# A change to a kernel

A Trainium2 kernel in raw Bass. Each change is traced through the code before it is run; then its result is given, and at the end why.

## The inputs

From the reference program:

~~~python
D_MODEL = 1024
BATCH = 1
SEQ = 512
DEPTH = 2
HEAD_DIM = 64
BLOCK = 128
DIFF_HEADS = 6
DIFF_QK_DIM = HEAD_DIM // 2
DIFF_V_DIM = HEAD_DIM
DIFF_WIDTH = DIFF_HEADS * DIFF_V_DIM
GMLP_GROUPS = 4
GMLP_GROUP_DIM = 64
GMLP_WIDTH = GMLP_GROUPS * GMLP_GROUP_DIM
CHUNK = 128
SWA_HEADS = 6
SWA_KV_HEADS = 2
SWA_GROUP = SWA_HEADS // SWA_KV_HEADS
SWA_WIDTH = SWA_HEADS * HEAD_DIM
WINDOW = 128
MIX_WIDTH = DIFF_WIDTH + GMLP_WIDTH + SWA_WIDTH
IN_SIZES = (DIFF_HEADS * 2 * DIFF_QK_DIM, DIFF_HEADS * 2 * DIFF_QK_DIM, DIFF_WIDTH,
            GMLP_WIDTH, GMLP_WIDTH,
            SWA_WIDTH, SWA_KV_HEADS * HEAD_DIM, SWA_KV_HEADS * HEAD_DIM)
IN_WIDTH = 384 + 384 + 384 + 256 + 256 + 384 + 128 + 128
D_FF = ((-(-8 * D_MODEL // 3) + 255) // 256) * 256
PLE_DIM = 256
N_ATTN_HEADS = DIFF_HEADS + SWA_HEADS
ALIBI_MAX_EXP = 8.0
EPS = 1e-6
NEG_INF = -1e30
RET_HEADS = 4
RET_DK = 128
RET_DV = 128
RET_CHUNK = 128
RET_THETA = 10000.0
DIL_HEADS = 8
DIL_DH = 64
def setup_inputs(seed=0):
    out = dict(first_inputs(seed))
    for name, value in second_inputs(seed + 1).items():
        if name != "x":
            out[name + "_2"] = value
    return out
def setup_inputs(seed=0):
    import zlib
    import numpy as np
    out = dict(_drawn_inputs(seed))
    spreads = {}
    factors = {'lam_q2': 6.723,
     'gmlp_ln_b': 4.587,
     'swa_sinks': 5.18,
     'g_ple_gate': 3.877,
     'ffn_pre_norm_2': 4.539,
     'gla_b_a_2': 5.654,
     'ffn_post_norm_2': 4.741}
    for name, (base, spread) in spreads.items():
        noise = np.random.default_rng([zlib.crc32(name.encode()), seed]).standard_normal(out[name].shape)
        drawn = base * np.exp(spread * noise) if base else spread * noise
        out[name] = __import__('jax').numpy.asarray(drawn.astype(out[name].dtype))
    for name, factor in factors.items():
        out[name] = (out[name] * factor).astype(out[name].dtype)
    return out
~~~

## The kernel

This version passes the check below. Parts that the changes do not touch are left out, as marked.

~~~python
import math
from contextlib import ExitStack
import numpy as np
import concourse.bass as bass
from concourse import mybir
F32 = mybir.dt.float32
F32R = mybir.dt.float32r
I32 = mybir.dt.int32
ACT = mybir.ActivationFunctionType
ALU = mybir.AluOpType
AX = mybir.AxisListType
P = 128
D = 1024
S = 512
KT = D // P
TB = S // P
EPS = 1e-6
NEG = -1e30
FT = 2816 // P
# ... lines 20 to 26 stand in the diff
DIFF_H, SWA_H, DIL_H, RET_H, GLA_H = 6, 6, 8, 4, 4
GLA_CHUNK = 64
GLA_DV = 256
AQ, AK, AV, BU, BV, CQ, CK, CV = 0, 3, 6, 9, 11, 13, 16, 17
# ... lines 31 to 50 left out
def linears():
    out = []
    for l in range(LAYERS):
        out += [(f"a_in{l}", 18, 18, 16 if l else 8), (f"a_out{l}", 8, 0, 9), (f"a_ffn_in{l}", PLAIN, PLAIN + PAIRS_ST, 16),
# ... lines 55 to 63 left out
        self.n, self.u0, self.w0, self.e0, self.m0, self.moving = n, u0, w0, e0, m0, moving
# ... lines 65 to 74 left out
    at, n = {}, 0
# ... lines 76 to 82 left out
        at[name] = n
# ... lines 84 to 89 left out
def program(nc, x_in, p_in, weights, cols_in, gmlp_in, dist_in, ident_in, rotary_in,
# ... lines 91 to 93 left out
    with ExitStack() as ctx:
# ... lines 95 to 98 left out
        at = {}
# ... lines 100 to 108 left out
        w_raw = sb("w_raw", [P, RING, UNIT])
# ... lines 110 to 158 left out
        unit_done, half_done = sem("unit_done"), sem("half_done")
        mv_free, mixed_free, mix_in_free = sem("mv_free"), sem("mixed_free"), sem("mix_in_free")
        out_done, last_out = sem("out_done"), sem("last_out")
        bank_free = sem("bank_free")
# ... lines 163 to 171 left out
        silu_done, hidden_ready = sem("silu_done"), sem("hidden_ready")
# ... lines 173 to 205 left out
        st_loaded = [[sem(f"st_{row}_loaded{i}") for row in ("gate", "up")] for i in range(2)]
        st_sum, st_hi, st_lo = sem("st_sum"), sem("st_hi"), sem("st_lo")
# ... lines 208 to 212 left out
        def unit_loop(eng, n, body, tail=0):
# ... lines 214 to 235 left out
        def state(n, h):
            tile, c0 = (n - 1) // 2, (n - 1) % 2 * GLA_DV
# ... lines 238 to 413 left out
        FFN = {n: FT * i for i, n in enumerate(("a_ffn_in0", "a_ffn_in1", "b_pre_in0", "b_post_in0", "b_pre_in1",
# ... lines 415 to 417 left out
        class Pairs:
            def __init__(self, name):
                L, i = lin[name], ffn_no(name)
# ... lines 421 to 430 stand in the diff
                def homes(y, big, scr):
                    ys = [wide(y[:, 2 * j:2 * j + 2, :]) for j in range(1, 4)]
                    tail = [wide(big[:, FT + 2 * j:FT + 2 * j + 2, :]) for j in range(3)]
                    return {B11: ys[0], T3: ys[1], T1: ys[2], B21: tail[0], B22: tail[1], T2: tail[2],
                            T4: wide(scr[:, 6:8, :])}
                self.full, self.low = homes(y, big, scr), homes(y_r, big_r, scr_r)
                tabs = [tab_r[:, 1024 * j:1024 * (j + 1)].rearrange("p (a c) -> p a c", c=S // 2) for j in range(2)]
                pair = lambda t: t.rearrange("p (s a) (b c) -> p s (a b) c", s=2, c=S // 2)
                self.normal = [pair(y[:, 2:6, :]), pair(big[:, FT:FT + 4, :])]
# ... lines 440 to 446 stand in the diff
                return self.block(w_hi, form, n)
            def lo(self, form, n=1):
                return self.block(w_lo, form, n)
# ... lines 450 to 456 stand in the diff
                return banks[5 if p % 2 else 7]
        def pair_loop(eng, first, last, body):
# ... lines 459 to 464 stand in the diff
        def hidden_slot(name):
            return 0 if name[0] == "a" else 4
        Z_AT = {(4, 1): (0, 1), (5, 0): (2, 3)}
# ... lines 468 to 481 left out
        def _(sp):
            def load(u, slot):
                return sp.dma_start(w_raw[:, slot, :], weights[bass.ds(u, 1), :, :].rearrange("u p n -> p (u n)"))
            sp.dma_start(cols[:, :], cols_in).then_inc(cols_loaded, 16)
            for u in range(RING):
                load(u, u).then_inc(w_loaded[u], 16)
                for k in ((0,), (1,), (2, 3), (4, 5, 6, 7))[u]:
                    sp.dma_start(x[:, k, :], x_in[:, k, :]).then_inc(x_loaded[k], 16)
# ... lines 490 to 496 stand in the diff
                        sp.wait_ge(st_sum, after.sum0 + 4 * (p + 1))
                    load(w0 + c, c % RING).then_inc(w_loaded[c % RING], 16)
                c0 += RING if after else 0
                turns = (c1 - c0) // RING
                if turns:
                    with sp.Fori(0, turns) as t:
                        for j in range(RING):
                            sp.wait_ge(w_lo_ready, t * RING + c0 - RING + j + 1)
                            load(t * RING + w0 + c0 + j, (c0 + j) % RING).then_inc(w_loaded[(c0 + j) % RING], 16)
                for c in range(c0 + turns * RING, c1):
                    sp.wait_ge(w_lo_ready, c - RING + 1)
                    load(w0 + c, c % RING).then_inc(w_loaded[c % RING], 16)
# ... lines 509 to 515 stand in the diff
                    load_row(0, p, 0)
                    load_row(0, p, 1)
                def body(t, p):
                    if p == 2:
                        sp.wait_ge(st_lo, st.lo0 + 5)
                    else:
                        sp.wait_ge(st_sum, t * 8 + st.sum0 + 4 * (p - 1))
                    load_row(t, p, 0)
                    sp.wait_ge(st_lo, t * 14 + st.lo0 + 7 * (p - 1) + (4 if p == 2 else 2))
# ... lines 525 to 533 stand in the diff
                before = Pairs(after) if after else None
                plain(c0, L.u0 + PLAIN, L.w0 - L.u0, before)
                pairs(name)
                c0, after = L.u0 + PLAIN, name
            plain(c0, UNITS, lin[after].w0 - lin[after].u0 + 2 * FT - PLAIN, Pairs(after))
            for half in range(2):
                for k in range(0, KT, 2):
                    sp.wait_ge(y_ready, KT * half + k + 2)
                    sp.dma_start(y_out[:, k:k + 2, HALF[half]], y[:, k:k + 2, HALF[half]]).then_inc(out_stored, 16)
            sp.wait_ge(out_stored, 16 * KT)
        @block.gpsimd
        def _(pool):
            def split(u, slot, pieces=1):
                pool.wait_ge(w_hi_ready, u + 1)
                for i in range(pieces):
                    at = slice(i * UNIT // pieces, (i + 1) * UNIT // pieces)
                    last = nc.gpsimd.tensor_tensor(w_lo[:, slot, at], w_raw[:, slot, at],
                                                   w_hi[:, slot, at].bitcast(F32), ALU.subtract)
# ... lines 552 to 600 left out
            def gmlp_rows(l, step):
                pool.wait_ge(gnorm_ready, TB * (l + 1))
                row, op = (tab[:, 256:512], ALU.add) if step else (tab[:, 0:256], ALU.mult)
# ... lines 604 to 613 left out
            def rotate(s):
                i, m = s - 4, B_TILES[s]
                pool.wait_ge(bank_free, lin["b_mix_in0"].e0 + s + 1)
# ... lines 617 to 738 left out
        def _(act):
            chain = Chain(act, act_chain)
            def weight_hi(slot, loads):
                act.wait_ge(w_loaded[slot], loads)
                nc.scalar.activation(w_hi[:, slot, :], w_raw[:, slot, :], ACT.Copy).then_inc(w_hi_ready, 1)
            def after_unit(L, t, s):
                act.wait_ge(unit_done, t * RING + L.u0 + s + 1)
# ... lines 746 to 758 left out
            def take_e(l, n):
                up = lin[f"a_ple_up{l}"]
                if n % 4 == 3:
                    act.wait_ge(unit_done, up.u0 + n // 4 + 1)
# ... lines 763 to 858 left out
            def ffn_in(name):
                L, st = lin[name], Pairs(name)
                def silu(s):
                    act.wait_ge(bank_free, L.e0 + s + 1)
                    ring = (s // 2) % 2
                    nc.scalar.activation(s1[:, ring, :], g1[:, ring, :], ACT.Silu).then_inc(silu_done, 1)
                def form_high(form):
                    order = (B11, T1, T2, T3, B22, B21, T4)
                    act.wait_ge(form_sum, st.form0 + order.index(form) + 1)
                    nc.scalar.activation(st.high[form], st.full[form], ACT.Copy).then_inc(form_hi, 1)
# ... lines 869 to 875 stand in the diff
                    high(form, st.sum(form), more)
                def product_done(t, p, n):
                    act.wait_ge(st_prod, t * 14 + st.prod0 + 7 * p + n)
                def fifth_copy(t, p):
                    product_done(t, p, 2)
                    if p >= 2:
                        act.wait_ge(st_u, t * 2 + st.u_0 + p - 1)
# ... lines 883 to 886 left out
                                         ACT.Copy).then_inc(st_copy, 1)
                def down_cast(i):
                    act.wait_ge(hidden_ready, FFN[name] + i + 1)
                    nc.scalar.activation(mvh[:, hidden_slot(name) + i, :], big[:, i, :], ACT.Copy).then_inc(mv_hi, 1)
# ... lines 891 to 899 stand in the diff
                    nc.scalar.activation(parted[:, p % 2, 0:S // 2], st.chain_bank(p)[:, 0:S // 2],
                                         ACT.Copy).then_inc(st_copy, 1)
                    if p == 0:
                        form_high(T3)
# ... lines 904 to 907 left out
                    if q < PAIRS_ST:
# ... lines 909 to 913 left out
                    if q < PAIRS_ST:
# ... lines 915 to 919 left out
                    raw_high(t, p, A22, 1, 1, 1 if q < PAIRS_ST else 3)
                    if p:
                        sixth_copy(t, p)
                    if q < PAIRS_ST:
# ... lines 924 to 932 left out
                    if q < PAIRS_ST:
                        sum_high(t, q, S4)
                    if q == PAIRS_ST - 1:
                        act.wait_ge(mv_free, st.i + 1)
                        down_cast(0)
                        down_cast(1)
# ... lines 939 to 945 stand in the diff
                    if s == 4:
                        form_high(B11)
# ... lines 948 to 960 stand in the diff
                act.wait_ge(unit_done, L.u0 + PLAIN)
                form_high(B21)
                form_high(B22)
                period(0, 0)
                period(0, 1)
                pair_loop(act, 2, PAIRS_ST - 2, period)
                period(0, PAIRS_ST - 2)
                period(0, PAIRS_ST - 1)
            def down_high(in_name, i):
                c, st = lin[in_name].u0 + PLAIN + i, Pairs(in_name)
                act.wait_ge(st_prod, st.prod0 + 7 * (PAIRS_ST - 1) + (5, 7, 7, 10)[i])
                weight_hi(c % RING, 16 * (c // RING + 1))
            def ffn_out(name, in_name, tail=0):
                L, f0, slot0 = lin[name], FFN[in_name], hidden_slot(name)
                def cast(t, s):
                    act.wait_ge(hidden_ready, t * RING + f0 + s + 1)
                    src = big[:, bass.ds(t * RING + s, 1), :].rearrange("p a b -> p (a b)")
                    nc.scalar.activation(mvh[:, slot0 + s % 4, :], src, ACT.Copy).then_inc(mv_hi, 1)
# ... lines 979 to 990 left out
                def body(t, s):
                    after_unit(L, t, s)
                    cast(t, s + 4)
# ... lines 994 to 996 left out
            def window_high(l, b):
                act.wait_ge(a_pv, 7 * l + 3 + b + 1)
                if b == 0:
                    act.wait_ge(unit_done, lin[f"a_in{l}"].u0 + 18)
# ... lines 1001 to 1128 left out
            def silus(L, tiles, unit=None):
                act.wait_ge(bank_free, L.e0 + (tiles[-1] if unit is None else unit) + 1)
                for m in tiles:
                    nc.scalar.activation(big[:, m, :], big[:, m, :], ACT.Silu).then_inc(mixer_gates, 1)
            def beside_gla(at):
# ... lines 1134 to 1152 left out
                if at in NORM_AT:
                    h = NORM_AT[at]
                    act.wait_ge(gla_shift, h + 1)
                    for b in range(TB):
                        i = slice(4 * h + b, 4 * h + b + 1)
                        c0 = b % 2 * GLA_DV
# ... lines 1159 to 1191 left out
            for l in range(LAYERS):
# ... lines 1193 to 1208 left out
                def out_taken(i):
# ... lines 1210 to 1212 left out
                    else:
                        act.wait_ge(unit_done, L.u0 + k + 1)
# ... lines 1215 to 1228 left out
                for n in range(8):
                    if n < 7:
                        act.wait_ge(out_done, 7 * ffn_no(f"a_ffn_out{l}") + n + 1)
                    else:
                        act.wait_ge(unit_done, lin[f"a_ffn_out{l}"].u0 + FT)
# ... lines 1234 to 1246 left out
                def z_taken(i):
                    k, half = GATE_ITEMS[i]
                    act.wait_ge(bank_free, L.e0 + i + 1)
# ... lines 1250 to 1284 left out
        def _(dve):
# ... lines 1286 to 1342 left out
            def low_weights(u):
                slot = u % RING
# ... lines 1345 to 1355 left out
            def enter_halves(name, gain, norm, update, beside):
                L = lin[name]
                low_weights(L.u0 + 1)
                def low(k, half):
                    at = part(half)
                    dve.wait_ge(mv_hi, L.m0 + KT * half + k + 1)
                    nc.vector.scalar_tensor_tensor(out=mvl[:, k, at], in0=x[:, k, at], scalar=col(gain, k),
                                                   in1=mvh[:, k, at].bitcast(F32), op0=ALU.mult,
                                                   op1=ALU.subtract).then_inc(mv_lo, 1)
# ... lines 1365 to 1375 left out
            def add_down(name):
                def update(k):
                    if k < 7:
                        dve.wait_ge(out_done, 7 * ffn_no(name) + k + 1)
                    else:
                        dve.wait_ge(unit_done, lin[name].u0 + FT)
# ... lines 1382 to 1384 left out
            def add_mix(l):
                L = lin[f"b_mix_out{l}"]
                def update(k):
                    dve.wait_ge(unit_done, L.u0 + k + 1)
# ... lines 1389 to 1391 left out
            def enter_mixed(l):
                L, gain, mixed = lin[f"b_post_in{l}"], f"b_post{l}", add_mix(l)
                def low(k):
                    dve.wait_ge(mv_hi, L.m0 + k + 1)
                    nc.vector.scalar_tensor_tensor(out=mvl[:, k, :], in0=x[:, k, :], scalar=col(gain, k),
                                                   in1=mvh[:, k, :].bitcast(F32), op0=ALU.mult,
                                                   op1=ALU.subtract).then_inc(mv_lo, 1)
# ... lines 1399 to 1405 left out
            def ffn_in(name):
                L, f0, st = lin[name], FFN[name], Pairs(name)
                def unit(s):
                    ring = (s // 2) % 2
                    dve.wait_ge(unit_done, L.u0 + s + 1)
                    dst = (g1 if s % 2 == 0 else u1)[:, ring, :]
                    nc.vector.tensor_tensor(dst, banks[LIN[s % 4]][:, :], rstd_b[:, :], ALU.mult).then_inc(bank_free, 1)
                    if s % 2:
                        dve.wait_ge(silu_done, f0 + s // 2 + 1)
                        dve.wait_ge(bank_free, L.e0 + s + 1)
                        nc.vector.tensor_tensor(big[:, s // 2, :], s1[:, ring, :], u1[:, ring, :],
                                                ALU.mult).then_inc(hidden_ready, 1)
# ... lines 1418 to 1428 left out
                def form_low(form):
                    order = (B11, T1, T2, B21, B22, T3, T4)
                    dve.wait_ge(form_hi, st.form0 + order.index(form) + 1)
                    nc.vector.tensor_tensor(st.low[form], st.full[form], st.high[form].bitcast(F32),
                                            ALU.subtract).then_inc(form_lo, 1)
                def low(form, src, more, n=1):
                    nc.vector.tensor_tensor(st.lo(form, n), src, st.hi(form, n).bitcast(F32),
                                            ALU.subtract).then_inc(st_lo, more)
                def high_ready(t, q, n):
                    dve.wait_ge(st_hi, t * 14 + st.hi0 + 7 * q + n)
                def summed(t, q, form, a, b):
                    nc.vector.tensor_tensor(st.sum(form), a, b, ALU.add).then_inc(st_sum, 1)
                def sum_ready(t, q, n):
                    dve.wait_ge(st_sum, t * 8 + st.sum0 + 4 * q + n)
# ... lines 1443 to 1449 stand in the diff
                    summed(t, q, S2, st.sum(S1), st.raw(q, 0, 0))
                def fourth_sum(t, q):
                    sum_ready(t, q, 2)
                    summed(t, q, S4, st.sum(S2), st.raw(q, 0, 1))
                def third_sum(t, q):
                    summed(t, q, S3, st.raw(q, 0, 0), st.raw(q, 1, 0))
                def hidden(t, p):
                    product_done(t, p + 1, 3)
                    dve.wait_ge(silu_done, t * 2 + st.f0 + p + 1)
                    dve.wait_ge(st_u, t * 2 + st.u_0 + p + 1)
                    dst = big[:, bass.ds(t * 2 + PLAIN // 2 + p, 1), :].rearrange("p a b -> p (a b)")
                    nc.vector.scalar_tensor_tensor(out=dst, in0=st.chain_bank(p)[:, :], scalar=-1.0,
                                                   in1=g1[:, p % 2, :], op0=ALU.mult,
                                                   op1=ALU.mult).then_inc(hidden_ready, 1)
# ... lines 1464 to 1473 left out
                def period(t, p):
                    q = p + 1
                    more = q < PAIRS_ST
                    if more:
                        high_ready(t, q, 2)
                        low(A11, st.raw(q, 0, 0), 1)
# ... lines 1480 to 1508 left out
                    dve.wait_ge(st_copy, t * 6 + st.copy0 + 3 * p + 3)
# ... lines 1510 to 1515 left out
                    if more:
                        third_sum(t, q)
                        high_ready(t, q, 7)
                        low(S2, st.sum(S2, 2), 2, 2)
                def tail():
                    for s in range(4):
                        unit(s)
                    for k in range(KT):
                        normal(k)
                        if k == 1:
                            unit(4)
                    full = st.full
                    dve.wait_ge(dve_chain, chain.n)
                    nc.vector.tensor_tensor(full[T1], full[B11], full[T3], ALU.subtract).then_inc(form_sum, 1)
                    unit(5)
                    dve.wait_ge(form_sum, st.form0 + 2)
                    nc.vector.scalar_tensor_tensor(out=full[T2], in0=full[T1], scalar=-1.0, in1=full[B22], op0=ALU.mult,
                                                   op1=ALU.subtract).then_inc(form_sum, 1)
                    nc.vector.tensor_tensor(full[T3], full[B22], full[T3], ALU.subtract).then_inc(form_sum, 3)
                    dve.wait_ge(form_sum, st.form0 + 3)
                    nc.vector.scalar_tensor_tensor(out=full[T4], in0=full[T2], scalar=-1.0, in1=full[B21], op0=ALU.mult,
# ... lines 1537 to 1563 stand in the diff
                    period(0, 1)
                    pair_loop(dve, 2, PAIRS_ST - 2, period)
                    period(0, PAIRS_ST - 2)
                    period(0, PAIRS_ST - 1)
                    hidden(0, PAIRS_ST - 1)
                tail()
            def ffn_out(name):
                L, slot0 = lin[name], hidden_slot(name)
                def body(t, s):
                    dve.wait_ge(mv_hi, t * RING + L.m0 + s + 1)
                    src = big[:, bass.ds(t * RING + s, 1), :].rearrange("p a b -> p (a b)")
                    nc.vector.tensor_tensor(mvl[:, slot0 + s % 4, :], src, mvh[:, slot0 + s % 4, :].bitcast(F32),
                                            ALU.subtract).then_inc(mv_lo, 1)
# ... lines 1577 to 1580 left out
                for f in range(4, 6):
                    body(0, f)
                with dve.Fori(0, (FT - 6) // RING) as t:
                    for j in range(RING):
                        body(t, 6 + j)
# ... lines 1586 to 1589 left out
            def mixer_unit(s):
                L, m = lin["b_mix_in0"], B_TILES[s]
                src, i = banks[LIN[s % 4 if s < B_DENSE else s % 2]], s - 4
                dve.wait_ge(unit_done, L.u0 + s + 1)
# ... lines 1594 to 1691 left out
            def attention_slot(l, n):
                def scale_scores(g, c):
                    h = g.heads[c // 2 if g.diff else c]
                    if g.diff:
                        at = c
                        ge(dve, a_exp, ITEMS * l + g.item0 - 4 + c + 1 if g.n else 0)
                        bias, slope, first = diff_dist[:, 384 - g.qb * P:896 - g.qb * P], diff_slopes[h], 3e38
                    else:
# ... lines 1700 to 1703 left out
                        c0 = (g.kb0 - g.qb + 1) * P
                        bias, slope, first = swa_dist[:, c0:c0 + g.w], swa_slopes[h], neg_sinks[:, h:h + 1]
# ... lines 1706 to 1835 left out
            def gmlp_gate(l, g):
                dve.wait_ge(mix_taken, 2 * l + g + 1)
                dve.wait_ge(bank_free, lin[f"a_in{l}"].e0 + PLACE[BU + g] + 1)
# ... lines 1839 to 1844 left out
            def evacuate(l, s):
                L = lin[f"a_in{l}"]
                src = banks[LIN[s % 4 if s < 9 else s % 2]][:, :]
                dve.wait_ge(unit_done, L.u0 + s + 1)
# ... lines 1849 to 1913 left out
            def gla_stats(h):
                dve.wait_ge(gla_o, 2 * h + 2)
                for b in range(TB):
                    c0 = b % 2 * GLA_DV
# ... lines 1918 to 1935 left out
            def gla_unit(s):
                L, m = lin["b_mix_in1"], G_TILES[s]
                dve.wait_ge(unit_done, L.u0 + s + 1)
                nc.vector.tensor_tensor(big[:, m, :], banks[LIN[s if s < RING else s % 2]][:, :], rstd_b[:, :],
                                        ALU.mult).then_inc(bank_free, 1)
                if s == 0:
                    dve.wait_ge(bank_free, L.e0 + 1)
# ... lines 1943 to 1962 left out
            for l in range(LAYERS):
# ... lines 1964 to 1992 left out
                def gate_taken(i):
# ... lines 1994 to 1996 left out
                    else:
                        dve.wait_ge(unit_done, L.u0 + k + 1)
# ... lines 1999 to 2080 left out
        def _(pe):
# ... lines 2082 to 2087 left out
            def low_last(bank, u, tiles, last, half=None):
                slot, at = u % RING, part(half)
# ... lines 2090 to 2098 left out
            def wide(name):
                L = lin[name]
                mixed = name.startswith("b_mix_out")
                def body(t, s):
                    slot = (L.u0 + s) % RING
                    pe.wait_ge(w_lo_ready, t * RING + L.u0 + s + 1)
                    bank = mix_bank(int(name[-1]), s) if mixed else banks[LIN[s % 4]]
                    if not mixed:
                        pe.wait_ge(bank_free, t * RING + L.e0 + s - 3)
                    for k in range(8):
                        last = three(bank, slot, k, k, k == 0, k == 7)
                    last.then_inc(unit_done, 1)
# ... lines 2111 to 2148 left out
            def halves(norm, product):
                for half in range(2):
                    for i in range(SPLIT_FROM, KT):
# ... lines 2152 to 2155 left out
                        last.then_inc(unit_done if half else half_done, 1)
# ... lines 2157 to 2160 left out
            def from_x(name, beside=None, units=None, after=None):
                L, body = wide(name)
                half, m0 = None, L.m0
                def of_x(j, k):
                    last = three(banks[LIN[j]], (L.u0 + j) % RING, k, k, k == 0, k == KT - 1, half)
                    if k == KT - 1 and half != 0:
                        last.then_inc(unit_done, 1)
                def first_tiles():
                    pe.wait_ge(ones_set, 1)
                    keep_clock(20)
                    for k in range(RING):
# ... lines 2172 to 2176 left out
                        pe.wait_ge(bank_free, L.e0 + k - 3)
# ... lines 2178 to 2197 left out
                if name in SPLIT_PRE:
                    half = 0
                    for k in range(KT):
# ... lines 2201 to 2205 left out
                        if k < RING:
                            pe.wait_ge(w_hi_ready, L.u0 + k + 1)
                            if after.startswith("a_ple"):
                                pe.wait_ge(bank_free, L.e0 - 2 + min(k, 2))
# ... lines 2210 to 2217 left out
                for k in range(RING if name == "a_in0" else 0, KT - 3):
# ... lines 2219 to 2221 left out
                    if k < RING:
                        pe.wait_ge(w_lo_ready, L.u0 + k + 1)
                        pe.wait_ge(bank_free, L.e0 + k - 3)
# ... lines 2225 to 2238 left out
                if name in SPLIT_PRE:
                    done = RING + 1
                    pe.wait_ge(w_hi_ready, L.u0 + done)
                    pe.wait_ge(bank_free, L.e0 + done - 4)
                    low_last(banks[LIN[RING % 4]], L.u0 + RING, range(KT), True).then_inc(unit_done, 1)
                if in_pairs(name):
# ... lines 2245 to 2247 left out
                    pe.wait_ge(bank_free, L.e0 + s - 3)
# ... lines 2249 to 2253 left out
                    last.then_inc(unit_done, 1)
# ... lines 2255 to 2264 left out
            def paired_units(name):
                L, st = lin[name], Pairs(name)
                def product(t, p, bank, weight, n_hi, n_lo, form, begin, more=1):
                    if p == 0:
                        order = (B11, T1, T2, B21, B22, T3, T4)
                        pe.wait_ge(form_hi, st.form0 + order.index(form) + 1)
                        pe.wait_ge(form_lo, st.form0 + order.index(form) + 1)
                    pe.wait_ge(st_hi, t * 14 + st.hi0 + 7 * p + n_hi)
                    high, low = st.high[form], st.low[form]
# ... lines 2274 to 2278 left out
                    pe.wait_ge(st_lo, t * 14 + st.lo0 + 7 * p + n_lo)
# ... lines 2280 to 2284 left out
                def fourth(t, p, more=1):
                    pe.wait_ge(st_u, t * 2 + st.u_0 + p + 1)
                    product(t, p + 1 if p else 0, st.chain_bank(p)[:, 0:S // 2], A22, 4 if p else 11, 2 if p else 11, T4,
                            False, more)
                def copied(t, p, n):
                    pe.wait_ge(st_copy, t * 6 + st.copy0 + 3 * p + n)
                def period(t, p):
# ... lines 2292 to 2295 left out
                    elif p:
                        pe.wait_ge(hidden_ready, t * 2 + st.f0 + p - 1)
# ... lines 2298 to 2303 left out
                    product(t, p, chained, S2, 5 if p else 6, 7, T2, False)
# ... lines 2305 to 2311 left out
                pair_loop(pe, 2, PAIRS_ST, period)
                down_first(name.replace("in", "out"), lambda: fourth(0, PAIRS_ST - 1, 3))
            def down_first(name, fourth_last):
                L, st, at = lin[name], Pairs(name.replace("out", "in")), hidden_slot(name)
                slot = L.u0 % RING
                def high(n):
                    w = w_hi[:, slot, n * P:(n + 1) * P]
                    nc.tensor.matmul(banks[BACK[n]][:, :], w, mvh[:, at, :], start=True, stop=False)
                    nc.tensor.matmul(banks[BACK[n]][:, :], w, mvl[:, at, :], start=False, stop=False)
                def low(n):
                    return nc.tensor.matmul(banks[BACK[n]][:, :], w_lo[:, slot, n * P:(n + 1) * P], mvh[:, at, :],
                                            start=False, stop=False)
                pe.wait_ge(w_hi_ready, L.u0 + 1)
                pe.wait_ge(mv_lo, L.m0 + 1)
                high(0)
                high(1)
                pe.wait_ge(w_lo_ready, L.u0 + 1)
                low(0)
                low(1)
                for n in (2, 5):
                    high(n)
# ... lines 2333 to 2349 stand in the diff
                    body(0, i)
                turns = (L.n - tail - done - head) // RING
                if turns:
                    with pe.Fori(0, turns) as t:
                        for j in range(RING):
                            body(t, done + head + j)
            def last_mixed(l):
# ... lines 2357 to 2362 left out
                last.then_inc(unit_done, 1)
            def gla_out():
                L, body = wide("b_mix_out1")
                def of_cat(j, k):
                    last = three(mix_bank(1, j), (L.u0 + j) % RING, k, k, k == 0, k == KT - 1)
                    if k == KT - 1:
                        last.then_inc(unit_done, 1)
# ... lines 2370 to 2384 left out
                for i in range(RING, KT - 1):
                    if i == RING:
                        pe.wait_ge(bank_free, lin["b_mix_in1"].e0 + 25)
                    body(0, i)
                last_mixed(1)
            def down(name):
                L = lin[name]
                def body(t, s):
                    slot = (L.u0 + s) % RING
                    pe.wait_ge(w_lo_ready, t * RING + L.u0 + s + 1)
                    pe.wait_ge(mv_lo, t * RING + L.m0 + s + 1)
                    for n in range(8):
                        last = three(banks[BACK[n]], slot, n, hidden_slot(name) + s % 4, False, s == FT - 1)
                        if s == FT - 1 and n < 7:
                            last.then_inc(out_done, 1)
                    last.then_inc(unit_done, 1)
# ... lines 2401 to 2415 left out
                for n in range(8):
                    for f in (FT - 2, FT - 1):
                        last = three(banks[BACK[n]], (L.u0 + f) % RING, n, f % 4, False, f == FT - 1)
                        if n == 7:
                            last.then_inc(unit_done, 1)
# ... lines 2421 to 2438 left out
            def ple_tile(l, n):
# ... lines 2440 to 2450 left out
                last.then_inc(unit_done if n4 == 3 else ple_done, 1)
# ... lines 2452 to 2458 left out
            def mixer_slot(n):
                L = lin["b_mix_in0"]
                r = n - DIL_GROUPS
                def scores():
# ... lines 2463 to 2465 left out
                    if n == 0:
                        pe.wait_ge(bank_free, L.e0 + B_DENSE - 1)
# ... lines 2468 to 2481 left out
                def weigh_values(p):
                    qb, t, e = dil_pair(p)
                    c0 = 64 * (2 * t + e)
# ... lines 2485 to 2493 left out
                def products(half):
# ... lines 2495 to 2497 left out
                    for i in range(n0, n0 + B_WORK[n][half]):
                        s, k = B_DENSE + i // 8, i % 8
                        if k == 0:
                            pe.wait_ge(w_lo_ready, L.u0 + s + 1)
                            pe.wait_ge(bank_free, L.e0 + s - 1)
                        last = three(banks[LIN[s % 2]], (L.u0 + s) % RING, k, k, k == 0, k == 7)
                        if k == 7:
                            last.then_inc(unit_done, 1)
# ... lines 2506 to 2517 left out
                if n in RV_SLOT:
                    i = RV_SLOT[n]
                    pe.wait_ge(bank_free, L.e0 + B_PLACE[VT["b0"][0][i]] + 1)
# ... lines 2521 to 2574 left out
            def out_part(i, k):
                L = lin["b_mix_out0"]
                if k == 4:
                    pe.wait_ge(w_lo_ready, L.u0 + i + 1)
                    pe.wait_ge(bank_free, lin["b_mix_in0"].e0 + 28)
# ... lines 2580 to 2582 left out
                if k == 3:
                    last.then_inc(unit_done, 1)
# ... lines 2585 to 2599 left out
            def attention_slot(l, n):
                L = lin[f"a_in{l}"]
                def scores(n):
# ... lines 2603 to 2606 left out
                    if n == 0:
                        pe.wait_ge(bank_free, L.e0 + AV)
                    if n == DIFF_GROUPS:
                        pe.wait_ge(bank_free, L.e0 + PLACE[CK] + 1)
# ... lines 2611 to 2635 left out
                def products(half):
                    n0 = FIRST[n] + (WORK[n][0] if half else 0)
                    for i in range(n0, n0 + WORK[n][half]):
# ... lines 2639 to 2642 left out
                        if k == 0:
                            pe.wait_ge(w_lo_ready, L.u0 + s + 1)
                            pe.wait_ge(bank_free, L.e0 + s - 1)
                        last = three(banks[LIN[s % 2]], (L.u0 + s) % RING, k, k, k == 0, k == 7)
                        if k == 7:
                            last.then_inc(unit_done, 1)
# ... lines 2649 to 2652 left out
                if n == 0:
                    pe.wait_ge(bank_free, L.e0 + AV + 3)
                    transpose_value(f"a{l}", 2, banks[4])
                if n in VT_SLOT:
                    i = VT_SLOT[n]
                    pe.wait_ge(bank_free, L.e0 + PLACE[VT[f"a{l}"][0][i]] + 1)
# ... lines 2659 to 2748 left out
            def partial(l, i, tiles):
                out = lin[f"a_out{l}"]
                for k, moving in tiles:
                    if k == 0:
                        pe.wait_ge(w_lo_ready, out.u0 + i + 1)
                        if i < 2:
                            pe.wait_ge(bank_free, lin[f"a_in{l}"].e0 + 17 + i)
                    pe.wait_ge(mv_lo, moved(l, moving) + 1)
                    last = three(banks[BACK_A[i]], (out.u0 + i) % RING, k, k, k == 0, k == KT - 1)
                if k == KT - 1:
                    last.then_inc(unit_done, 1)
# ... lines 2760 to 2776 left out
            def gate_units(l):
                L = lin[f"a_gate{l}"]
                def product(i, k, half):
# ... lines 2780 to 2782 left out
                    if k == 0:
                        pe.wait_ge(bank_free, L.e0 + n - 3)
# ... lines 2785 to 2797 left out
            def values_beside(l, s):
                if s in (7, 8):
                    pe.wait_ge(bank_free, lin[f"a_in{l}"].e0 + s)
                    transpose_value(f"a{l}", s - 7, banks[4 + s - 7])
            def beside_mixer(s):
                if s in DV_UNIT:
                    pe.wait_ge(bank_free, lin["b_mix_in0"].e0 + DV_UNIT[s] + 1)
                    transpose_value("b0", DV_UNIT[s])
            def beside_gla(at):
                L = lin["b_mix_in1"]
                if at == min(Z_AT):
                    pe.wait_ge(tables, 16 * 8)
                    pe.wait_ge(alow_ready, 1)
                    pe.wait_ge(bank_free, L.e0 + RING)
# ... lines 2812 to 2836 left out
                if at in GV_AT:
                    i = GV_AT[at]
                    pe.wait_ge(bank_free, L.e0 + 9 + i + 1)
# ... lines 2840 to 2846 left out
            def gla_kv(h, part_n):
# ... lines 2848 to 2852 left out
                for n in range(4 * part_n, min(4 * part_n + 4, 7)):
                    b, p0, c0 = n // 2, 64 * (n % 2), n // 2 % 2 * GLA_DV
# ... lines 2855 to 2858 left out
            def gla_values(h, i):
# ... lines 2860 to 2865 left out
                for b in (2 * i, 2 * i + 1):
                    c0 = b % 2 * GLA_DV
# ... lines 2868 to 2891 left out
            def gla_units():
                L = lin["b_mix_in1"]
                for s in range(RING, 25):
                    pe.wait_ge(w_lo_ready, L.u0 + s + 1)
                    pe.wait_ge(bank_free, L.e0 + (s - 3 if s < 6 else s - 1))
# ... lines 2897 to 2923 left out
            for l in range(LAYERS):
                from_x(f"b_pre_in{l}", after=None if l else "a_ple1")
                down(f"b_pre_out{l}")
                if l == 0:
# ... lines 2928 to 2931 left out
                    body = wide("b_mix_out0")[1]
# ... lines 2933 to 2951 left out
    order = [h for t in range(3) for h in (t, 3 + t)]
# ... lines 2953 to 2959 left out
        up = tiles_of(i["w_ple_up"][l])
# ... lines 2961 to 2980 left out
    at, n = column_layout()
# ... lines 2982 to 3060 left out
~~~

## The check

Each version is built for the chip and then run in the instruction-level simulator with its race detector on. The run must end, and the outputs must be finite and agree with the reference within bounds. A version can fail by a data race, a semaphore race, a deadlock, NaN or inf, wrong values, a read of memory that it has not written, or a refusal by the build. The simulator fills memory that was never written with NaN and refuses most reads of bytes that still belong to an earlier tile.

## Change 1, to the kernel above

~~~diff
--- before.py
+++ after.py
@@ -20,7 +20,7 @@
 LAYERS = 2
 RING = 4
 UNIT = 8 * P
-PLAIN, PAIRS_ST = 12, 16
+PLAIN, PAIRS_ST = 10, 17
 BLOCK = UNIT // 2
 A11, A12, S1, S3, S2, S4, A22 = range(7)
 B11, T1, T2, B21, B22, T3, T4 = range(7)
@@ -421,10 +421,11 @@
                 self.u0, self.e0, self.i = L.u0, L.e0, i
                 self.f0 = FFN[name] + PLAIN // 2
                 self.g0 = L.e0 + PLAIN
-                self.sum0, self.hi0, self.lo0 = 64 * i, 116 * i, 116 * i
-                self.prod0, self.copy0, self.u_0 = 115 * i, 48 * i, PAIRS_ST * i
+                self.sum0, self.hi0, self.lo0 = 4 * PAIRS_ST * i, (7 * PAIRS_ST + 4) * i, (7 * PAIRS_ST + 4) * i
+                self.prod0, self.copy0, self.u_0 = (7 * PAIRS_ST + 3) * i, 3 * PAIRS_ST * i, PAIRS_ST * i
+                self.slot0 = L.u0 + PLAIN
                 self.form0 = 7 * i
-                self.loads0 = 16 * (PAIRS_ST // 2) * i
+                self.loads0 = (16 * ((PAIRS_ST + 1) // 2) * i, 16 * (PAIRS_ST // 2) * i)
                 m = 4 if name[0] == "a" else 0
                 wide = lambda t: t.rearrange("p a (b c) -> p (a b) c", c=S // 2)
                 late = [wide(t[:, m + j:m + j + 2, :]) for t in (mvh, mvl) for j in (0, 2)]
@@ -440,7 +441,7 @@
                 self.high = {B11: wide(scr_r[:, 8:10, :]), T1: tabs[0], T2: tabs[1]}
                 self.high.update(zip((B21, B22, T3, T4), late))
             def block(self, of, form, n=1):
-                at = (2 * (self.u0 % RING) + form) % 8
+                at = (2 * (self.slot0 % RING) + form) % 8
                 return of[:, at // 2:(at + n + 1) // 2, :].rearrange("p a b -> p (a b)")[
                     :, at % 2 * BLOCK:at % 2 * BLOCK + n * BLOCK]
             def hi(self, form, n=1):
@@ -450,7 +451,7 @@
             def sum(self, form, n=1):
                 return self.block(w_sum, form, n)
             def raw(self, p, row, half):
-                return w_raw[:, (self.u0 + 2 * (p % 2) + row) % RING, half * BLOCK:(half + 1) * BLOCK]
+                return w_raw[:, (self.slot0 + 2 * (p % 2) + row) % RING, half * BLOCK:(half + 1) * BLOCK]
             def chain_bank(self, p):
                 return banks[4 if p % 2 else 6]
             def side_bank(self, p):
@@ -459,6 +460,8 @@
             with eng.Fori(0, (last - first) // 2) as t:
                 for j in range(2):
                     body(t, first + j)
+            if (last - first) % 2:
+                body(0, last - 1)
         parted = scr[:, 2:4, :]
         fifth = scr[:, 4, :].rearrange("p (a c) -> p a c", c=S // 2)
         DOWN_BEFORE = {"b_mix_in0": "b_pre_out0", "b_mix_in1": "b_pre_out1", "b_pre_in1": "b_post_out0"}
@@ -490,7 +493,7 @@
             sp.dma_start(ident[:, :], ident_in).then_inc(consts, 16)
             def plain(c0, c1, w0, after=None):
                 for c in range(c0, min(c0 + RING, c1)) if after else ():
-                    p = PAIRS_ST - 2 + (c - c0) // 2
+                    p = PAIRS_ST - 1 - (PAIRS_ST - 1 - (c - c0) // 2) % 2
                     if (c - c0) % 2:
                         sp.wait_ge(st_lo, after.lo0 + 7 * (p + 1) + 2)
                     else:
@@ -509,7 +512,7 @@
             def pairs(name):
                 L, st = lin[name], Pairs(name)
                 def load_row(t, p, row):
-                    slot = (L.u0 + 2 * (p % 2) + row) % RING
+                    slot = (st.slot0 + 2 * (p % 2) + row) % RING
                     load(t * 4 + L.w0 + PLAIN + 2 * p + row, slot).then_inc(st_loaded[p % 2][row], 16)
                 for p in range(2):
                     sp.wait_ge(w_lo_ready, L.u0 + PLAIN - RING + 2 * p + 2)
@@ -525,9 +528,7 @@
                     load_row(t, p, 1)
                 body(0, 2)
                 body(0, 3)
-                with sp.Fori(0, PAIRS_ST // 2 - 2) as t:
-                    for j in range(2):
-                        body(t, 4 + j)
+                pair_loop(sp, 4, PAIRS_ST, body)
             c0, after = RING, None
             for name in [n for n in lin if in_pairs(n)]:
                 L = lin[name]
@@ -869,7 +870,7 @@
                 def high(form, src, more=1):
                     nc.scalar.activation(st.hi(form), src, ACT.Copy).then_inc(st_hi, more)
                 def raw_high(t, p, form, row, half, more=1):
-                    act.wait_ge(st_loaded[p % 2][row], t * 16 + st.loads0 + 16 * (p // 2 + 1))
+                    act.wait_ge(st_loaded[p % 2][row], t * 16 + st.loads0[p % 2] + 16 * (p // 2 + 1))
                     high(form, st.raw(p, row, half), more)
                 def sum_high(t, q, form, more=1):
                     act.wait_ge(st_sum, t * 8 + st.sum0 + 4 * q + (S1, S2, S4, S3).index(form) + 1)
@@ -891,9 +892,7 @@
                 def period(t, p):
                     q = p + 1
                     product_done(t, p, 1)
-                    if p == 0:
-                        act.wait_ge(hidden_ready, st.f0 - 1)
-                    elif p == 1:
+                    if p < 2:
                         act.wait_ge(hidden_ready, st.f0)
                     else:
                         ge(act, bank_free, t * 2 + st.g0 + p - 1)
@@ -939,7 +938,7 @@
                 def first_high(form, n, more=1):
                     act.wait_ge(st_sum, st.sum0 + n)
                     high(form, st.sum(form), more)
-                for s in range(8):
+                for s in range(PLAIN - RING):
                     after_unit(L, 0, s)
                     if s % 2 == 0:
                         silu(s)
@@ -948,13 +947,13 @@
                     if s == 5:
                         form_high(T1)
                         form_high(T2)
-                act.wait_ge(unit_done, L.u0 + 9)
+                act.wait_ge(unit_done, L.u0 + PLAIN - 3)
                 raw_high(0, 0, A11, 0, 0, 2)
-                silu(8)
-                act.wait_ge(unit_done, L.u0 + 10)
+                silu(PLAIN - 4)
+                act.wait_ge(unit_done, L.u0 + PLAIN - 2)
                 first_high(S1, 1)
                 first_high(S3, 2)
-                silu(10)
+                silu(PLAIN - 2)
                 first_high(S2, 3, 2)
                 raw_high(0, 0, A12, 0, 1)
                 first_high(S4, 4)
@@ -1443,7 +1442,7 @@
                 def product_done(t, p, n):
                     dve.wait_ge(st_prod, t * 14 + st.prod0 + 7 * p + n)
                 def first_sum(t, q):
-                    dve.wait_ge(st_loaded[q % 2][1], t * 16 + st.loads0 + 16 * (q // 2 + 1))
+                    dve.wait_ge(st_loaded[q % 2][1], t * 16 + st.loads0[q % 2] + 16 * (q // 2 + 1))
                     summed(t, q, S1, st.raw(q, 1, 0), st.raw(q, 1, 1))
                 def second_sum(t, q):
                     sum_ready(t, q, 1)
@@ -1537,27 +1536,25 @@
                                                    op1=ALU.subtract).then_inc(form_sum, 1)
                     unit(6)
                     form_low(B11)
+                    form_low(T1)
                     unit(7)
-                    form_low(T1)
-                    form_low(T2)
-                    unit(8)
                     high_ready(0, 0, 2)
                     low(A11, st.raw(0, 0, 0), 2)
-                    unit(9)
                     first_sum(0, 0)
                     third_sum(0, 0)
-                    dve.wait_ge(unit_done, L.u0 + 11)
+                    form_low(T2)
+                    dve.wait_ge(unit_done, L.u0 + PLAIN - 1)
                     second_sum(0, 0)
                     dve.wait_ge(st_sum, st.sum0 + 3)
                     summed(0, 0, S4, st.sum(S2), st.raw(0, 0, 1))
                     high_ready(0, 0, 4)
                     low(S1, st.sum(S1, 2), 2, 2)
-                    unit(10)
+                    unit(8)
                     high_ready(0, 0, 7)
                     low(A12, st.raw(0, 0, 1), 1)
                     high_ready(0, 0, 8)
                     low(S2, st.sum(S2, 2), 2, 2)
-                    unit(11)
+                    unit(9)
                     for form in (B21, B22, T3, T4):
                         form_low(form)
                     period(0, 0)
@@ -2333,17 +2330,17 @@
                     low(n)
                 fourth_last()
                 pe.wait_ge(hidden_ready, st.f0 + PAIRS_ST - 1)
-                high(6)
-                low(6)
+                high(3)
+                low(3)
                 pe.wait_ge(bank_free, L.e0 - 1)
+                high(4)
+                low(4)
+                pe.wait_ge(bank_free, L.e0)
                 high(7)
                 low(7)
-                pe.wait_ge(bank_free, L.e0)
-                high(4)
-                low(4)
                 pe.wait_ge(hidden_ready, st.f0 + PAIRS_ST)
-                high(3)
-                low(3).then_inc(unit_done, 1)
+                high(6)
+                low(6).then_inc(unit_done, 1)
             def rest(L, body, done, tail=0):
                 head = (L.n - tail - done) % RING
                 for i in range(done, done + head):
~~~

### Trace

1. Hunks in diff order.
   - Constants: `PLAIN, PAIRS_ST` go 12, 16 → 10, 17.
   - `Pairs.__init__`: semaphore bases become formulas; new `slot0`; `loads0` becomes a tuple by parity.
   - `block` and `raw`: slot base `u0` → `slot0` (w_hi, w_lo, w_sum, w_raw).
   - `pair_loop`: extra body for an odd count.
   - `plain`: which pair frees each slot.
   - `load_row` slot; the SP pair loop now goes through `pair_loop`.
   - ACT `raw_high`: `loads0[p % 2]`. ACT `period`: both p = 0 and p = 1 wait for `st.f0`.
   - ACT prologue: range 6 and PLAIN-relative waits and silus.
   - DVE `first_sum`: tuple. DVE tail: units 0..9 reordered with sums and form lows.
   - PE `down_first`: bank order and waits.

2. Counts. 10 + 2·17 = 44 = 2·FT, as 12 + 32 was. With PAIRS_ST = 16 the formulas give sum 64, hi and lo 116, prod 115, copy 48, which are the old constants. With 17 they are 68, 123, 122, 51. Even pairs 0,2..16 number 9 and odd ones 8, so `loads0` steps by 144 and 128. That matches the loads on each `st_loaded[p % 2]`. `f0 = FFN + 5`, and 5 + 17 = 22 hidden tiles.

3. Slots. Do pair rows land where plain units have been used up? `slot0 = u0 + 10`, so pair 0 takes the slots of units 6 and 7 and pair 1 those of 8 and 9. SP waits `w_lo_ready, L.u0 + PLAIN - RING + 2 * p + 2`: u0+8 and u0+10, covering exactly those units. With 12 the old `u0` was congruent to `u0 + PLAIN`; with 10 it is not, which `slot0` accounts for. Blocks start at `2 * (slot0 % 4)`, always even, so the n = 2 ranges S1/S3 and S2/S4 each stay in one slot, and no range wraps.

4. SP loop. `pair_loop(sp, 4, 17)` has 13 pairs: 6 turns cover 4..15, then `body(0, 16)`. Turn 0 at p = 4 waits `sum0 + 12`, turn 5 at p = 5 waits `40 + sum0 + 16 = sum0 + 56` (pairs 0..13), and p = 16 waits `sum0 + 60` (pairs 0..14), freeing the row 0 slot of pair 14. Weight index: turn 5, p = 5 gives 20 + 10, matching pair 15; the last gives 2·16. All are right.

5. `plain` after pairs. c−c0 = 0,1 give p = 16; 2,3 give p = 15. Pair 16 is even and occupies slot0, slot0+1; pair 15 has slot0+2, slot0+3. The waits are sum 68, lo 121, sum 64, lo 114. All are reachable (totals 68 and 123). Waiting on the later pair first only delays the other two loads. The producers of sum 68 and lo 121 do not need those loads, so no cycle arises.

6. Other engines' loops. ACT and DVE: `pair_loop(…, 2, 15)` runs 6 turns (2..13), then `body(0, 14)`, then periods 15 and 16 explicitly. `q == PAIRS_ST - 1` is met in period 15, outside the loop. PE: 2..16 is 15 pairs, 7 turns through 15, then 16; then `fourth(0, 16, 3)`. Offsets such as `t * 14 + 7 * p` with t = 0, p = 14 are direct. None is counted twice.

7. The ring buffers. Units 8 and 9 are tile 4, ring 0, where formerly the last tile was ring 1. Pair 0 also uses index 0 of `parted` and `g1`. Could ACT overwrite ring 0 before tile 4 is finished? The new `if p < 2: act.wait_ge(hidden_ready, st.f0)` requires the multiply of tile 4. The DVE writes of g1 come after `unit(9)`, which waited for `silu_done` of tile 4. Closed whichever of g1, u1, s1 the scratch aliases.

8. ACT and DVE prologues together. ACT: s = 0..5 with silus 0, 2, 4, then `unit_done u0+7`, A11 (hi 2), `silu(6)`, `unit_done u0+8`, S1 (3), S3 (4), `silu(8)`, S2 (6), A12 (7), S4 (8).
   DVE: `unit(5)` needs silu(4), issued at s = 4 ahead of `form_high(B11)`. `unit(6)` only evacuates. `form_low(B11)` and `form_low(T1)` need ACT's forms from s = 4, 5. `unit(7)` needs `silu(6)`, behind A11, whose load needs w_lo_ready u0+8. The lines making unit 7's w_hi after unit 3 sit in the left-out rest of `after_unit`, unchanged.
   Then hi 2, low A11, sums 1 and 2; ACT can issue S1 and S3. DVE: form_low(T2), u0+9, sums 3 and 4, hi 4, low S1, `unit(8)`. This releases `bank_free e0+9` for `silu(8)`, then S2, A12, S4, satisfying hi 7 and 8. `unit(9)` finds `silu_done` for tile 4. Its hidden_ready f0 precedes `form_low(B21)`, so ACT's period 0 wait cannot close a cycle with T3.

9. Overwrites in the prologue. A11's w_hi goes into unit 6's slot after u0+7; S1/S3 into unit 7's after u0+8; S2/S4 after sum 3, which follows DVE's u0+9. If w_sum shares storage with w_lo (declaration left out), is S1's sum too early? `unit(7)` waits `unit_done, L.u0 + s + 1` = u0+8 before `first_sum`, and u0+9 stands before `second_sum`. These are the same distances from the end as in the old code. S2 is taken from S1 before `low(S1…)` replaces it.

10. PSUM at the junction. Pairs use banks 6/7 (even) and 4/5 (odd). Old order: BACK[6] after hidden of pair 14 (bank 6), BACK[7] after its side release, BACK[4] after pair 15's side release, BACK[3] after its hidden. That order is consistent with BACK[6], [7], [4], [3] being banks 6, 7, 5, 4. New: hidden of pair 15 → n = 3 (bank 4); `e0 - 1` → n = 4 (5); `e0` → n = 7 (7); hidden of pair 16 → n = 6 (6). The Trainium skill says engines on one bank and quadrant at once raise a collision, so the order matters; the parity swap keeps each bank behind its own reader. `unit_done` moves to `low(6)`, still the last matmul.

11. First pair's banks. LIN is left out. For pair 2, `hidden_ready, t * 2 + st.f0 + p - 1` is f0 + 1, after every plain evacuation. For pair 0 the printed lines show no conflict, but this is not decisive.

12. `down_high`: slot `c % RING` = slot0 + i, holding A11/A12, S1/S3, S2/S4, A22, each behind its product count 5, 7, 7, 10. `w_loaded` counts run on the continuous unit number, which pairs skip, so the shift by 2 leaves 16·(c//4+1) right.

13. Weighing: no printed fault was found. The riskiest access is ring 0 of the scratch shared by tile 4 and pair 0, closed by `act.wait_ge(hidden_ready, st.f0)`; next is the bank order in `down_first`, closed by the swapped parity. Residual doubt lies in left-out lines that might hold a literal 12 or 16 or a bank assumption. The forecast is that the change passes.

Verdict before the run: it passes the check (chance of passing: 83 in 100).

### Result

The version passed the check. It also gave the right result on a Trainium2 chip.

## Why change 1 passed

A near version failed with a data race:

~~~text
RaceCondition: Single-core race (core 0)
WRITE(w_raw) without proper synchronization with prior op WRITE(w_raw) that updates st_gate_loaded0 to 144, but this WRITE only waited on st_gate_loaded0 >= 128. Both are SDMA packets (numbered per (queue, engine) ring, over the whole run, in the order their producers registered them): prior is packets on HWDGE queue of SP (qSPDynamicHW) engines 0,1,2,3,4,5,6,7,8,9,10,11,12,13,14,15 (#78 on engine 0); current is packets on HWDGE queue of SP (qSPDynamicHW) engines 0,1,2,3,4,5,6,7,8,9,10,11,12,13,14,15 (#80 on engine 0): same ring (engine 0), but no packet from #78 up to (not including) #80 carr [cut]
[cut]
~~~

From that version to this one:

~~~diff
--- before.py
+++ after.py
@@ -494,5 +494,5 @@
             def plain(c0, c1, w0, after=None):
                 for c in range(c0, min(c0 + RING, c1)) if after else ():
-                    p = PAIRS_ST - 2 + (c - c0) // 2
+                    p = PAIRS_ST - 1 - (PAIRS_ST - 1 - (c - c0) // 2) % 2
                     if (c - c0) % 2:
                         sp.wait_ge(st_lo, after.lo0 + 7 * (p + 1) + 2)
~~~

The easiest place to break is the handover of ring slots from the last pairs to the next plain units. With `PAIRS_ST = 17`, pairs 0 to 16 alternate between two slot pairs, so pair 16 (even) holds `slot0` and `slot0 + 1`, and pair 15 holds the other two. The first two loads in `plain` reuse pair 16's slots.

`p = PAIRS_ST - 1 - (PAIRS_ST - 1 - (c - c0) // 2) % 2` gives p = 16 for c−c0 = 0, 1 and p = 15 for 2, 3. The waits are `st_sum` base + 68, `st_lo` base + 121, then 64 and 114.

The near version's `PAIRS_ST - 2 + (c - c0) // 2` gave 15, 15, 16, 16. Its first load waited only for base + 64, sums of pairs 0 to 15. In the message, 144 on `st_gate_loaded0` is the ninth even load, pair 16's, while 128 is pair 14's: the new `w_raw` write could overlap pair 16's own load. With 16 pairs both formulas give 14, 14, 15, 15, so the old count's even parity protected the earlier kernel.

The deciding rule is in the code and the message, and the Trainium skill's DMA page agrees: two DMAs on one queue that write the same bytes are not ordered by the queue; the first one's completion semaphore orders them. The near version on a chip: not run.

The trace in hindsight. The forecast was right. Step 5 decided it: it computed p = 16 and 15 and the waits 68, 121, 64, 114, which follow from the one line that the near version lacks; there the same waits come in the order 64, 114, 68, 121. Step 13 ranked the ring 0 scratch and the bank order above this handover, though the near run failed at the handover.

Steps 3, 4 and 6 recount correctly: 6 turns plus one body on SP, 7 turns plus one body on PE. Step 9's `w_sum` sharing, step 10's reading of `BACK`, and step 11's banks for pair 0 rested on left-out lines. The pass in the simulator with its race detector, and the right result on the chip, settle those doubts for this version only.

To carry over. When a change makes the count of double-buffered steps odd, work out by parity which last step holds each slot before the next phase reloads it, and check that each reload waits for that step's load and readers.
